# A change to a kernel

A Trainium2 kernel in raw Bass. Each change is traced through the code before it is run; then its result is given, and at the end why.

## The inputs

From the reference program:

~~~python
D_MODEL = 1024
BATCH = 1
SEQ = 512
DEPTH = 2
P_DIM = 256
D_FF = 2816
ML_HEADS = 4
ML_QK_DIM = 64
ML_V_DIM = 128
ML_CHUNK = 64
SW_Q_HEADS = 8
SW_KV_HEADS = 2
SW_HEAD_DIM = 64
WINDOW = 128
REL_BUCKETS = 32
REL_MAX_DIST = 128
EPS = 1e-6
ML_QK_W = ML_HEADS * ML_QK_DIM
ML_V_W = ML_HEADS * ML_V_DIM
SW_Q_W = SW_Q_HEADS * SW_HEAD_DIM
SW_KV_W = SW_KV_HEADS * SW_HEAD_DIM
SPLITS = (ML_QK_W, ML_QK_W, ML_V_W, ML_V_W, ML_HEADS, ML_HEADS, SW_Q_W, SW_KV_W, SW_KV_W, D_MODEL, D_MODEL)
D_IN = 2 * ML_QK_W + 2 * ML_V_W + 2 * ML_HEADS + SW_Q_W + 2 * SW_KV_W + 2 * D_MODEL
CHUNK = 128
D_MIX = D_MODEL
GMLP_HEADS = 4
GMLP_HEAD_DIM = 64
GMLP_W = GMLP_HEADS * GMLP_HEAD_DIM
SSD_HEADS = 6
SSD_HEAD_DIM = 64
SSD_W = SSD_HEADS * SSD_HEAD_DIM
SSD_GROUPS = 2
SSD_STATE = 64
SSD_CONV = 4
SSD_XBC = SSD_W + 2 * SSD_GROUPS * SSD_STATE
MLA_HEADS = 6
MLA_NOPE = 64
MLA_ROPE = 32
MLA_V = 64
MLA_W = MLA_HEADS * MLA_V
MLA_Q_RANK = 384
MLA_KV_RANK = 256
ROPE_BASE = 10000.0
def setup_inputs(seed=0):
    out = dict(first_inputs(seed))
    for name, value in second_inputs(seed + 1).items():
        if name != "x":
            out[name + "_2"] = value
    return out
def setup_inputs(seed=0):
    import zlib
    import numpy as np
    out = dict(_drawn_inputs(seed))
    spreads = {}
    factors = {'b_igate': 64.0,
     'q_norm': 6.9,
     'k_norm': 5.016,
     'sinks': 8.0,
     'ple_norm': 3.348,
     'norm_mix_g_2': 3.145,
     'gmlp_v_norm_g_2': 8.0,
     'gmlp_b_s_2': 8.0,
     'ssd_conv_b_2': 3.773,
     'ssd_norm_g_2': 18.49,
     'mla_q_norm_g_2': 8.0,
     'mla_kv_norm_g_2': 8.0,
     'norm_mlp_g_2': 2.956,
     'final_norm_g_2': 7.833,
     'ssd_d_2': 8.0}
    for name, (base, spread) in spreads.items():
        noise = np.random.default_rng([zlib.crc32(name.encode()), seed]).standard_normal(out[name].shape)
        drawn = base * np.exp(spread * noise) if base else spread * noise
        out[name] = __import__('jax').numpy.asarray(drawn.astype(out[name].dtype))
    for name, factor in factors.items():
        out[name] = (out[name] * factor).astype(out[name].dtype)
    return out
~~~

## The kernel

This version passes the check below. Parts that the changes do not touch are left out, as marked.

~~~python
from contextlib import ExitStack
import concourse.bass as bass
from concourse import mybir
F32 = mybir.dt.float32
F32R = mybir.dt.float32r
BF16 = mybir.dt.bfloat16
ALU = mybir.AluOpType
ACT = mybir.ActivationFunctionType
AX = mybir.AxisListType
P = 128
S = 512
D = 1024
KT = D // P
NT = S // P
EPS = 1e-6
# ... lines 16 to 30 left out
SSD_H = 6
MLA_H = 6
MLA_D = 96
# ... lines 34 to 36 left out
MLA_SCALE = 1.0 / float(MLA_D) ** 0.5
RAW_SLOTS = 2
SPLIT_SLOTS = 4
TILE_BANKS = 4
# ... lines 41 to 44 left out
S_FFN1, S_IN, S_GATE, S_A, S_B, S_OUT, S_FFN2, S_PLE = 0, 66, 84, 100, 104, 108, 116, 182
# ... lines 46 to 53 stand in the diff
C_PICK = C_ROT
C_SEL = C_ROT + MLA_D
CONSTS = 8 * P
TOEP = 384
TOEP_REP = P // SW_H
class Block1:
    base_slab, slabs, base_tile, tiles = 0, B1_SLABS, 0, B1_TILES
    norms, base_norm = 4, 0
class Block2:
    base_slab, slabs = 2 * B1_SLABS, B2_SLABS
    base_tile, tiles = 2 * B1_TILES, B2_TILES
# ... lines 65 to 67 left out
def at(layer, per_layer, const, i=None, step=0):
    e = const if layer is None else layer * per_layer + const
    return e if i is None else e + i * step
def program(nc, a):
    ctx = ExitStack()
    with ctx:
# ... lines 74 to 82 left out
        def sem(name):
            return ctx.enter_context(nc.semaphore(name))
# ... lines 85 to 101 left out
        tmp_all = place("tmp_all", [P, 4, S])
        tmp = [tmp_all[:, n, :] for n in range(4)]
# ... lines 104 to 106 left out
        acc = place("acc", [P, S])
        var = place("var", [P, S])
        const = place("const", [P, CONSTS])
        ones = place("ones", [P, P])
# ... lines 111 to 125 left out
        rope = place("rope", [P, S], offset=bias_at)
        region = cursor[0]
        assert region % 2048 == 0
        def at_kb(name, kb, shape, dt=F32):
            return place(name, shape, dt, offset=region + int(kb * 1024))
# ... lines 131 to 151 left out
        gate = [at_kb(f"gate{n}", kb, [P, S])
                for n, kb in enumerate((80, 82, 84, 86, 44, 46, 48, 42, 58, 60, 62, 64, 66))] + tmp[0:3]
# ... lines 154 to 159 left out
        ml = at_kb("ml", 0, [P, KT, S], F32R)
# ... lines 161 to 168 stand in the diff
        o_tok = at_kb("o_tok", 46, [P, NT, 384])
# ... lines 170 to 177 left out
        bs_now = at_kb("bs_now", 84, [2, 2, P])
# ... lines 179 to 190 stand in the diff
        out_tok = at_kb("out_tok", 0, [P, NT, D])
        assert region + 88 * 1024 <= nc.sbuf_usable_end, (region + 88 * 1024, nc.sbuf_usable_end)
        ident = const[:, C_IDENT:C_IDENT + P]
        mask_qs = const[:, C_MQS:C_MQS + P]
        mask_sq = const[:, C_MSQ:C_MSQ + P]
        tri_st = const[:, C_TRI:C_TRI + P]
        bank = [ctx.enter_context(nc.psum_tensor(f"bank{n}", [P, S], F32)) for n in range(4)]
        mb = ctx.enter_context(nc.psum_tensor("mb", [P, 4, S], F32))
        B4, B5, B6, B7 = (mb[:, n, :] for n in range(4))
        scratch = nc.dram_tensor("toeplitz_rows", [SW_H, P, TOEP], F32, kind="Internal").ap()
        names = """split_done slab_used hi_ready tile_ready tile_evacuated setup_first setup_const setup_rows setup_rel
# ... lines 202 to 208 left out
            sig_done mixed_ready p_landed p_turned pt_split sg_done half_read ple_added kr_landed
# ... lines 210 to 217 stand in the diff
        x_landed = [sem(f"x_landed{t}") for t in range(NT)]
# ... lines 219 to 221 left out
        def tiles_out(B, L, t, i=None, step=0):
            return at(L, B.tiles, B.base_tile + t + 1 + TILE_BANKS, i, step)
        def tiles_in(B, L, t, i=None, step=0):
            return at(L, B.tiles, B.base_tile + t + 1, i, step)
# ... lines 226 to 231 left out
        def _(sp):
            def load(B, L, n, view, src, i=None, step=0):
                need = sp.lower_val(at(L, B.slabs, B.base_slab + n + 1, i, step))
                sp.dma_start(view(raw[n % RAW_SLOTS]), src).wait_op(s.split_done, need, "sem-ge")\
# ... lines 236 to 245 left out
            sp.dma_start(ident, a["const_pack"][:, C_IDENT:C_IDENT + P]).then_inc(s.setup_first, 16)
# ... lines 247 to 298 left out
            with sp.Fori(0, 2) as L:
# ... lines 300 to 335 left out
                for u, (h0, heads, c0) in enumerate(((0, 6, 0), (0, 3, 64), (3, 3, 64))):
                    w = a["mla_w_kvb_2"][bass.ds(L, 1)].rearrange("l (k p) (h c) -> p (l k) h c", p=P, c=P)
                    for k in range(2):
                        dst = lambda r: r[:, k * heads * 64:(k + 1) * heads * 64].rearrange("p (h c) -> p h c", c=64)
                        src = w[:, k, h0:h0 + heads, c0:c0 + 64]
# ... lines 341 to 386 left out
        def _(pe):
# ... lines 388 to 614 left out
            def swa(L):
# ... lines 616 to 626 left out
                for h in range(ML_H):
                    rows = slice(32 * h, 32 * h + 32)
# ... lines 629 to 631 left out
                for n, u in enumerate(QK_ORDER):
# ... lines 633 to 636 left out
                    src = var[32 * u:32 * u + 32, :] if u < 4 else tmp[3][0:32, :]
# ... lines 638 to 716 left out
            def ple(L):
# ... lines 718 to 737 left out
                for half in range(2):
                    for u in range(4):
# ... lines 740 to 748 left out
                        if half:
                            last.then_inc(s.tile_ready, 2 if u == 3 else 1)
# ... lines 751 to 763 left out
            def more_in2(L, u):
                unit(Block2, L, S2_IN + u, T2_IN + u, xh, xl)
            def query_unit(L, h):
                unit(Block2, L, S2_QB + h // 2, T2_QB + h, cqh, cql, kts=3, c0=(h % 2) * P, pitch=2 * P,
                     new=h % 2 == 0)
            def gmlp(L):
# ... lines 770 to 772 left out
                pe.wait_ge(s.inv_var, norm_no(Block2, L, 0))
# ... lines 774 to 792 left out
                pe.wait_ge(s.small_landed, at(L, 5 * 16, 2 * 3 * 16 + 5 * 16))
                for k in range(2):
                    pe.matmul(mb[:, k, :], const[0:2, C_BACK:C_BACK + P], bs_now[:, k, None, :].to_broadcast([2, NT, P]),
                              start=True, stop=False)
                    for c in range(NT):
                        for par in range(2):
                            h = 2 * k + par
                            out = mb[64 * par:64 * par + 64, k, c * P:(c + 1) * P]
                            last = pe.matmul(out, gv_tok[:, c, h * 64:h * 64 + 64], ws_t[:, h, :], start=False,
# ... lines 802 to 815 stand in the diff
                    turn(B5[:, t * SSD_H:(t + 1) * SSD_H], acc[0:SSD_H, t * P:(t + 1) * P], SSD_H)
                    last = turn(B5[:, 64 + t * SSD_H:64 + (t + 1) * SSD_H], var[0:SSD_H, t * P:(t + 1) * P], SSD_H)
                last.then_inc(s.dcol_turned, 1)
                def products(j):
# ... lines 820 to 822 left out
                    for g in range(2):
                        pe.matmul(mb[:, 2 + g, c0:c0 + S - j * P], conv[64 * g:64 * g + 64, 3, j * P:(j + 1) * P],
                                  conv[64 * g:64 * g + 64, 4, j * P:S], start=True, stop=True).then_inc(s.cb_ready, 1)
                def decays(h):
                    if h == 1:
                        pe.wait_ge(s.dcol_copied, at(L, 1, 1))
                    elif h:
                        pe.wait_ge(s.sw_ready, at(L, 24, 4 * (h - 2) + 4))
                    pe.matmul(mb[:, h % 2, :], picked(h), rows_hl[64:96 + SSD_H, :], start=True, stop=True)\
                      .then_inc(s.abc_ready, 1)
# ... lines 833 to 869 stand in the diff
                        for side in range(2):
# ... lines 871 to 873 left out
                                             start=j == 0, stop=j == 3)
# ... lines 875 to 881 stand in the diff
                    pe.matmul(B7[half:half + 64, :], ones[:, 0:64], y_sq[:, k, :], start=True, stop=False)
                for half in (0, 64):
# ... lines 884 to 895 stand in the diff
                    take_slab(B, L, n)
                    h, l = wh[n % SPLIT_SLOTS], wl[n % SPLIT_SLOTS]
                    for t in range(NT):
                        if part == 0:
                            open_tile(B, L, T2_KVB + 3 + t)
                        out = bank[(B.base_tile + T2_KVB + 3 + t) % TILE_BANKS][:, part * 192:part * 192 + 192]
# ... lines 902 to 908 left out
                        if part:
                            last.then_inc(s.tile_ready, 1)
                values(0)
                values(1)
                pe.wait_ge(s.rot_done, at(L, 2, 2))
                pe.wait_ge(s.tile_evacuated, tiles_out(B, L, T2_KVB + 6))
                pe.wait_ge(s.key_rows, at(L, 1, 1))
                def logits(c):
                    h, n = c // NT, c % NT
# ... lines 918 to 924 stand in the diff
                def turned(c):
# ... lines 926 to 932 left out
                def weighted(c):
# ... lines 934 to 940 stand in the diff
                        pe.wait_ge(s.ao_done, at(L, 3, h // 2))
# ... lines 942 to 946 left out
                def pair_turned(i):
                    pe.wait_ge(s.ao_scaled, at(L, MLA_H, 2 * i + 2))
# ... lines 949 to 951 left out
# ... lines 952 to 963 stand in the diff
# ... lines 964 to 970 left out
                pe.wait_ge(s.ssd_done, at(L, 3, 3))
                for part in range(2):
                    if part:
                        pe.wait_ge(s.ao_done, at(L, 3, 3))
                    for u in range(4):
# ... lines 976 to 985 left out
                        if part:
                            last.then_inc(s.tile_ready, 1)
# ... lines 988 to 1044 left out
        def _(act):
# ... lines 1046 to 1056 left out
            def ahead(B, L, n, count, i=None, step=0):
                for k in range(count):
                    if n + k + AHEAD < B.slabs:
                        round_hi(B, L, n + k + AHEAD, i, step)
# ... lines 1061 to 1212 left out
            act.dma_start(const[:, P:CONSTS], a["const_pack"][:, P:CONSTS]).then_inc(s.setup_const, 16)
            act.dma_start(sel4[:], a["sel4"]).then_inc(s.setup_const, 16)
            def copy_x(j):
                act.activation(x_sb[:, j, :], x_banks[j], ACT.Copy).then_inc(s.setup_copied, 1)
# ... lines 1217 to 1241 left out
            def gmlp(L):
                for u in range(4):
                    act.wait_ge(s.tile_evacuated, tiles_out(Block2, L, T2_IN + u))
                    act.activation(proj2[:, u, :], proj2[:, u, :], ACT.Gelu_apprx_tanh)
                if L == 0:
                    act.dma_start(rope[:], a["rope_pack"]).then_inc(s.rope_landed, 16)
                act.drain()
                act.activation(gv_sq[:], proj2[:, 2:4, :], ACT.Square).then_inc(s.gv_squared, 1)
                ahead(Block2, L, S2_IN + 4, 2)
                act.wait_ge(s.gv_inv, at(L, 1, 1))
                act.activation(tmp[1][:], tmp[0][:], ACT.Sqrt).then_inc(s.gv_rs, 1)
                ahead(Block2, L, S2_IN + 6, 4)
# ... lines 1254 to 1260 stand in the diff
                act.activation(tmp[1][0:SSD_H, :], tmp[3][0:SSD_H, :], ACT.Exp, scale=-1.0)
# ... lines 1262 to 1278 stand in the diff
                    c0 = 2 * P if j == 3 else 0
                    for g in range(2):
                        act.wait_ge(s.cb_ready, at(L, 8, 2 * j + g + 1 if j < 2 else 8))
# ... lines 1282 to 1314 stand in the diff
                act.activation(v_tok[:, :, :, 64], ones[:, 0:NT * MLA_H].rearrange("p (t h) -> p t h", t=NT), ACT.Copy)
                act.drain()
                for t in range(NT):
                    n = T2_KVB + 3 + t
                    act.wait_ge(s.tile_ready, tiles_in(Block2, L, n))
                    act.activation(v_tok[:, t, :, 0:64],
                                   bank[(Block2.base_tile + n) % TILE_BANKS][:, 0:6 * 64].rearrange("p (h c) -> p h c", h=MLA_H),
                                   ACT.Copy, scale=small[:, 56 + t:57 + t]).then_inc(s.tile_evacuated, 1)
# ... lines 1323 to 1327 left out
                for c in range(NT * MLA_H):
# ... lines 1329 to 1333 left out
                    act.activation(prob[:, c % 4, 0:w], bank[c % TILE_BANKS][:, 0:w], ACT.Exp,
                                   bias=small[:, 32 + n:33 + n], scale=-1.0).then_inc(s.ae_ready, 1)
                    if c:
                        copied(c - 1)
                    if c == 10:
                        act.wait_ge(s.y_scaled, at(L, 1, 1))
                        act.activation(xh[:, 2:5, :], tmp_all[:, 1:4, :], ACT.Copy).then_inc(s.y_rounded, 1)
# ... lines 1341 to 1362 left out
            for j in range(4):
                act.activation(y_sb[0][:, j, :], x_sb[:, j, :], ACT.Copy, scale=last_gain(j)).then_inc(s.fin_y, 1)
            act.wait_ge(s.ss_ready, half_no(Last, None, 0, 0))
            for j in range(4, KT):
                act.wait_ge(s.tile_evacuated, tiles_out(Block2, 1, T2_MLP + 2 * (HALF2 + 8) - KT + j))
                act.activation(tmp[j - 4][:], x_sb[:, j, :], ACT.Square).then_inc(s.fin_squared, 1)
                act.activation(y_sb[1][:, j - 4, :], x_sb[:, j, :], ACT.Copy, scale=last_gain(j)).then_inc(s.fin_y, 1)
# ... lines 1370 to 1372 left out
            for t in range(NT):
                act.wait_ge(s.fin_turned, NT + t + 1)
                act.activation(out_tok[:, t, S:2 * S], bank[t][:], ACT.Copy, scale=small[:, 4 + t:5 + t]).then_inc(s.fin_scaled, 1)
        @block.vector
        def _(dve):
# ... lines 1378 to 1385 left out
            def read_tile(B, L, t, out, scale, i=None, step=0, rows=(0, P), inc=1):
                dve.wait_ge(s.tile_ready, tiles_in(B, L, t, i, step))
                r0, r1 = rows
                return dve.tensor_tensor(out, bank[(B.base_tile + t) % TILE_BANKS][r0:r1, :], scale[r0:r1, :], ALU.mult)\
                          .then_inc(s.tile_evacuated, inc)
# ... lines 1391 to 1396 left out
            def x_times_gain(j, g):
# ... lines 1398 to 1400 left out
                dve.scalar_tensor_tensor(out=xl[:, j, :], in0=x, scalar=g[:, j:j + 1],
                                         in1=xh[:, j, :].bitcast(F32), op0=ALU.mult, op1=ALU.subtract)\
# ... lines 1403 to 1409 stand in the diff
                last.then_inc(s.ss_ready, 1)
# ... lines 1411 to 1416 left out
            def norm(B, L, k, g):
# ... lines 1418 to 1426 left out
                invert(var[:], B4, 1.0 / D).then_inc(s.inv_var, 1)
# ... lines 1428 to 1430 left out
            def add_x(B, L, t, j, scale=1.0, inc=1):
                dve.wait_ge(s.tile_ready, tiles_in(B, L, t))
                dve.scalar_tensor_tensor(out=x_sb[:, j, :], in0=bank[(B.base_tile + t) % TILE_BANKS][:], scalar=scale,
                                         in1=x_sb[:, j, :], op0=ALU.mult, op1=ALU.add).then_inc(s.tile_evacuated, inc)
            dve.wait_ge(s.setup_t, 1)
            dve.tensor_copy(g_first, B7[:, 0:KT]).then_inc(s.setup_read, 1)
# ... lines 1437 to 1443 left out
            dve.tensor_copy(toep[:], B5[:, 0:TOEP]).then_inc(s.toep_row, 1)
# ... lines 1445 to 1563 left out
            def swa(L):
# ... lines 1565 to 1608 left out
                for b in range(8):
# ... lines 1610 to 1635 left out
                    src = B6[:, 0:2 * P].rearrange("p (i q) -> p i q", i=2)
# ... lines 1637 to 1695 left out
            def more_in2(L, u):
                tile = ORDER2[u]
                scaled_tile(Block2, L, 0, T2_IN + u, proj2[:, tile, :])
# ... lines 1699 to 1713 left out
            def gmlp(L):
# ... lines 1715 to 1719 left out
                invert(tmp[0][:], B4, 1.0 / (2 * P)).then_inc(s.gv_inv, 1)
                dve.wait_ge(s.ws_turned, at(L, 1, 1))
                dve.tensor_tensor(ws_t[:], B7.rearrange("p (h t) -> p h t", h=4),
                                  tri_st[:, None, :].to_broadcast([P, 4, P]), ALU.mult).then_inc(s.ws_copied, 1)
# ... lines 1724 to 1740 left out
                more_in2(L, U_DT)
                dve.drain()
                dve.wait_ge(s.small_landed, at(L, 5 * 16, 2 * 3 * 16 + 5 * 16))
                dve.tensor_scalar(tmp[2][0:SSD_H, :], proj2[0:SSD_H, 12, :], dt_now[:, 0:1], None, ALU.add)\
                   .then_inc(s.dt_pre, 1)
                dve.wait_ge(s.gm_psum, at(L, 1, 1))
                for k in range(2):
# ... lines 1748 to 1767 stand in the diff
                    dve.tensor_copy(mask16[:, 0, :], ident)
# ... lines 1769 to 1775 stand in the diff
                last.then_inc(s.xs_copied, 1)
                dve.wait_ge(s.dt_log, at(L, 1, 1))
                dve.scalar_tensor_tensor(out=var[0:SSD_H, :], in0=pre, scalar=0.0, in1=e1, op0=ALU.max, op1=ALU.add)
                dve.tensor_scalar(small[0:SSD_H, 2:3], small[0:SSD_H, 1:2], -1.0, None, ALU.mult)
                dve.drain()
                dve.tensor_scalar(tmp[0][0:SSD_H, :], var[0:SSD_H, :], small[0:SSD_H, 2:3], None, ALU.mult)
                dve.drain()
                dve.tensor_tensor_scan(acc[0:SSD_H, :], ones[0:SSD_H, 0:1].to_broadcast([SSD_H, S]), tmp[0][0:SSD_H, :], 0.0,
# ... lines 1784 to 1790 stand in the diff
                dve.drain()
                def decays(h):
                    dve.wait_ge(s.abc_ready, at(L, SSD_H, h + 1))
                    dve.tensor_tensor(tmp[h % 2][:].rearrange("p (t q) -> p t q", t=NT),
# ... lines 1795 to 1801 stand in the diff
                    dve.tensor_scalar(hi, proj2[:, 13 + k, :], g, None, ALU.mult)
                    dve.drain()
# ... lines 1804 to 1819 stand in the diff
                            o, w = ML_OFF[j], S - j * P
                            if h == 0:
# ... lines 1822 to 1885 stand in the diff
                       .then_inc(s.ssd_done, 1)
                def head_scaled(h):
                    dve.wait_ge(s.ao_ready, at(L, MLA_H, h + 1))
                    head = mb[:, 2 + h % 2, 0:NT * 65].rearrange("p (t c) -> p t c", t=NT)
                    share = small[:, 36 + 4 * (h % 2):40 + 4 * (h % 2)]
                    dve.reciprocal(share, head[:, :, 64])
                    dve.drain()
                    dve.tensor_tensor(o_tok[:, :, h * 64:h * 64 + 64], head[:, :, 0:64],
                                      share[:, :, None].to_broadcast([P, NT, 64]), ALU.mult).then_inc(s.ao_scaled, 1)
# ... lines 1895 to 1897 left out
                blocks = NT * MLA_H
                biggest(0)
                biggest(1)
# ... lines 1901 to 1907 stand in the diff
                    if c in (8, 16):
                        k = c // 8 - 1
                        split(xh[:, k, :], xl[:, k, :], proj2[:, k, :]).then_inc(s.ssd_done, 1)
# ... lines 1911 to 1960 left out
            for t in range(NT):
                dve.wait_ge(s.fin_turned, t + 1)
                src = mb[:, t, :] if t else out_tok[:, t, 0:S]
# ... lines 1964 to 1968 left out
def constants(np):
# ... lines 1970 to 1972 left out
    for half in range(2):
# ... lines 1974 to 1989 left out
    rope = np.ones((P, S), np.float32)
# ... lines 1991 to 2015 left out
~~~

## The check

Each version is built for the chip and then run in the instruction-level simulator with its race detector on. The run must end, and the outputs must be finite and agree with the reference within bounds. A version can fail by a data race, a semaphore race, a deadlock, NaN or inf, wrong values, a read of memory that it has not written, or a refusal by the build. The simulator fills memory that was never written with NaN and refuses most reads of bytes that still belong to an earlier tile.

## Change 1, to the kernel above

~~~diff
--- before.py
+++ after.py
@@ -46,8 +46,8 @@
 T_FFN1, T_IN, T_GATE, T_A, T_B, T_OUT, T_FFN2, T_PLE = 0, 52, 70, 86, 94, 102, 110, 162
 S2_IN, S2_QB, S2_KVB, S2_OUT, S2_MLP = 0, 18, 21, 24, 32
 T2_IN, T2_QB, T2_KVB, T2_OUT, T2_MLP = 0, 18, 24, 31, 39
-ORDER2 = [0, 1, 2, 3, 7, 8, 9, 10, 11, 12, 4, 5, 6, 13, 14, 15, 16, 17]
-U_DT, U_Z, U_C = 9, 10, 13
+ORDER2 = [0, 1, 2, 3, 7, 8, 9, 10, 11, 12, 13, 14, 15, 16, 17, 4, 5, 6]
+U_DT, U_C, U_Z = 9, 10, 15
 R_FFN1, R_MIX, R_FFN2, R_PLE, R_MLOUT, R_QN, R_KN, R1 = 0, 8, 16, 24, 32, 36, 37, 38
 Q_MIX, Q_MLP, Q_CQ, Q_CKV, Q_SSD, Q_GV, Q_CB, Q_CW, R2 = 0, 8, 16, 19, 21, 24, 26, 31, 51
 C_IDENT, C_ROT, C_DUP0, C_DUP1, C_MQS, C_MSQ, C_TRI, C_BACK = [P * n for n in range(8)]
@@ -161,8 +161,8 @@
         gate_sg = at_kb("gate_sg", 0, [P, KT, S])
         ple_sb = at_kb("ple_sb", 16, [P, S])
         proj2 = at_kb("proj2", 0, [P, 18, S])
-        q96 = [at_kb(f"q96_{h}", kb, [MLA_D, S]) for h, kb in enumerate((72, 74, 4, 6, 8, 10))]
-        k96 = at_kb("k96", 12, [MLA_D, MLA_H, S])
+        q_all = [at_kb(f"q_all{h}", kb, [P, S]) for h, kb in enumerate((72, 74, 4, 6, 8, 10))]
+        k_all = at_kb("k_all", 12, [P, MLA_H, S])
         conv = at_kb("conv", 36, [P, 5, S])
         xs_tok = at_kb("xs_tok", 46, [P, NT, 384])
         v_tok = at_kb("v_tok", 81, [P, NT, MLA_H, 65])
@@ -179,12 +179,13 @@
         cb_g0 = at_kb("cb0", 72, [P, 1280])
         cb_g1 = [at_kb(f"cb1_{j}", kb, [P, S - j * P]) for j, kb in enumerate((4, 6, 87, 7.5))]
         cb = [[cb_g0[:, ML_OFF[j]:ML_OFF[j] + S - j * P] for j in range(NT)], [c[:] for c in cb_g1]]
-        sd_w = at_kb("sd_w", 77, [P, 1280])
+        sd_w = [at_kb("sd_w0", 77, [P, 1280]), at_kb("sd_w1", 72, [P, 1280])]
         sd_p = [at_kb("sd_p0", 82, [P, 1280]), place("sd_p1", [P, 1280], offset=bias_at + 2048)]
         y_sq = at_kb("y_sq", 77, [P, 3, S])
         c_sq = at_kb("c_sq", 14, [P, 5, S])
         k_rot = at_kb("k_rot", 26, [P, S])
-        swapped = [at_kb(f"swapped{n}", 28 + 2 * n, [P, S]) for n in range(2)]
+        swapped = at_kb("swapped", 28, [P, S])
+        y_root = [at_kb(f"y_root{n}", 32 + 2 * n, [P, S]) for n in range(2)]
         prob = at_kb("prob", 60, [P, 4, S])
         prob_t = at_kb("prob_t", 52, [P, 4, S])
         y_sb = [at_kb("y_sb0", 32, [P, 4, S]), at_kb("y_sb1", 76, [P, 4, S])]
@@ -210,8 +211,8 @@
             gv_squared gv_ss gv_inv gv_rs gv_normed gv_turned gv_copied ws_landed ws_turned ws_copied
             gm_psum gm_done conv_done conv_silu z_silu xs_turned xs_copied
             dt_pre dt_log dt_rows_done dcol_turned dcol_copied cb_ready cb_copied abc_ready abc_copied sw_ready
-            sp_ready y_psum y_done y_squared y_ss y_inv y_rs y_bc y_bc_read y_scaled y_rounded ssd_done
-            c_squared c_ss c_inv c_rs c_bc c_scaled c_split rope_landed small_landed acc_made rk_psum rot_done
+            sp_ready y_psum y_added y_done y_squared y_ss y_inv y_rs y_scaled y_rounded ssd_done
+            c_squared c_ss c_inv c_rs c_split rope_landed small_landed rk_psum rot_done
             key_rows al_ready am_ready ae_ready at_ready at_copied ao_ready ao_scaled ot_ready ao_done
             fin_squared fin_y fin_turned fin_copied fin_scaled stored""".split()
         sm = {n: sem(n) for n in names}
@@ -802,14 +803,14 @@
                                              stop=c == NT - 1)
                 last.then_inc(s.gm_psum, 1)
             def ssd(L):
-                more_in2(L, U_Z)
+                more_in2(L, U_C)
                 pe.wait_ge(s.conv_silu, at(L, 1, 1))
                 pe.wait_ge(s.gm_done, at(L, 1, 1))
                 for t in range(NT):
                     for k in range(3):
                         last = turn(mb[:, t, k * P:(k + 1) * P], conv[:, k, t * P:(t + 1) * P])
                 last.then_inc(s.xs_turned, 1)
-                more_in2(L, U_Z + 1)
+                more_in2(L, U_C + 1)
                 pe.wait_ge(s.dt_rows_done, at(L, 1, 1))
                 pe.wait_ge(s.xs_copied, at(L, 1, 1))
                 for t in range(NT):
@@ -833,37 +834,34 @@
                 products(0)
                 pe.wait_ge(s.rows_split, at(L, 1, 3))
                 decays(0)
-                more_in2(L, U_Z + 2)
+                more_in2(L, U_C + 2)
                 decays(1)
                 products(1)
-                more_in2(L, U_C)
+                more_in2(L, U_C + 3)
                 products(2)
                 products(3)
                 for i in range(3):
-                    if i < 2:
-                        more_in2(L, U_C + 1 + 2 * i)
-                        decays(2 * i + 2)
-                        decays(2 * i + 3)
-                        more_in2(L, U_C + 2 + 2 * i)
+                    if i == 0:
+                        more_in2(L, U_C + 4)
+                        decays(2)
+                        decays(3)
+                        more_in2(L, U_Z)
+                    elif i == 1:
+                        pe.wait_ge(s.c_squared, at(L, 1, 1))
+                        for k in range(3):
+                            pe.matmul(B7[0:64, :], ones[:, 0:64], c_sq[:, k, :], start=k == 0, stop=k == 2)
+                        for k in range(2):
+                            last = pe.matmul(B7[64:P, :], ones[:, 0:64], c_sq[:, 3 + k, :], start=k == 0, stop=k == 1)
+                        last.then_inc(s.c_ss, 1)
+                        more_in2(L, U_Z + 1)
+                        decays(4)
+                        decays(5)
+                        more_in2(L, U_Z + 2)
+                        pe.wait_ge(s.c_inv, at(L, 1, 1))
                     else:
-                        pe.wait_ge(s.c_squared, at(L, 1, 1))
-                        pe.wait_ge(s.y_done, at(L, 3, 1))
-                        for k in range(3):
-                            pe.matmul(B6[0:64, :], ones[:, 0:64], c_sq[:, k, :], start=k == 0, stop=k == 2)
-                        for k in range(2):
-                            last = pe.matmul(B6[64:P, :], ones[:, 0:64], c_sq[:, 3 + k, :], start=k == 0, stop=k == 1)
-                        last.then_inc(s.c_ss, 1)
                         pe.wait_ge(s.c_split, at(L, 1, 1))
-                        for h in range(4):
-                            query_unit(L, h)
-                        pe.wait_ge(s.c_rs, at(L, 1, 1))
-                        pe.wait_ge(s.sw_ready, at(L, 24, 24))
-                        for g in range(2):
-                            rows = slice(64 * g, 64 * g + 64)
-                            last = pe.matmul(mb[:, g, :],
-                                             const[rows, C_IDENT + 64 * g:C_IDENT + 64 * g + 1].to_broadcast([64, P]),
-                                             tmp[2][rows, :], start=True, stop=True)
-                        last.then_inc(s.c_bc, 1)
+                        query_unit(L, 0)
+                        pe.wait_ge(s.y_added, at(L, 3, 1))
                     pe.wait_ge(s.sp_ready, at(L, 24, 8 * i + 8))
                     for j in range(NT):
                         o = ML_OFF[j]
@@ -875,7 +873,7 @@
                     last.then_inc(s.y_psum, 1)
             def mla(L):
                 B = Block2
-                for h in range(4, MLA_H):
+                for h in range(1, 4):
                     query_unit(L, h)
                 pe.wait_ge(s.y_squared, at(L, 1, 1))
                 for half, k in ((0, 0), (64, 2)):
@@ -884,12 +882,14 @@
                     last = pe.matmul(B7[half:half + 64, :], ones[half:half + 64, 0:64], y_sq[half:half + 64, 1, :],
                                      start=False, stop=True)
                 last.then_inc(s.y_ss, 1)
+                for h in range(4, MLA_H):
+                    query_unit(L, h)
                 for i in range(3):
                     unit(B, L, S2_KVB, T2_KVB + i, ckh, ckl, kts=2, c0=i * P, pitch=3 * P, new=i == 0)
-                pe.wait_ge(s.c_scaled, at(L, 1, 1))
-                pe.wait_ge(s.acc_made, at(L, 1, 1))
+                pe.wait_ge(s.c_rs, at(L, 1, 1))
+                pe.wait_ge(s.sw_ready, at(L, 24, 24))
                 for t in range(NT):
-                    last = pe.matmul(B4[:, t:t + 1], tmp[2][64:65, t * P:(t + 1) * P], ones[64:65, 0:1], start=True, stop=True)
+                    last = pe.matmul(B4[:, t:t + 1], var[64:65, t * P:(t + 1) * P], ones[64:65, 0:1], start=True, stop=True)
                 last.then_inc(s.rk_psum, 1)
                 def values(part):
                     n = S2_KVB + 1 + part
@@ -918,7 +918,7 @@
                     if c >= TILE_BANKS:
                         pe.wait_ge(s.ae_ready, at(L, 24, c - TILE_BANKS + 1))
                     out = bank[c % TILE_BANKS]
-                    pe.matmul(out[:, 0:(n + 1) * P], q96[h][:, n * P:(n + 1) * P], k96[:, h, 0:(n + 1) * P],
+                    pe.matmul(out[:, 0:(n + 1) * P], q_all[h][:, n * P:(n + 1) * P], k_all[:, h, 0:(n + 1) * P],
                               start=True, stop=False)
                     pe.matmul(out[:, n * P:(n + 1) * P], mask16[:, 0, :], mask16[:, 1, :], start=False, stop=True)\
                       .then_inc(s.al_ready, 1)
@@ -934,7 +934,7 @@
                     h, n = c // NT, c % NT
                     pe.wait_ge(s.at_copied, at(L, 24, c + 1))
                     if c == 0:
-                        pe.wait_ge(s.y_bc_read, at(L, 1, 1))
+                        pe.wait_ge(s.y_inv, at(L, 1, 1))
                     if n == 0 and h >= 2:
                         pe.wait_ge(s.ao_scaled, at(L, MLA_H, h - 1))
                     if n == 0 and h >= 3 and h % 2:
@@ -952,12 +952,6 @@
                 blocks = NT * MLA_H
                 for c in range(3):
                     logits(c)
-                pe.wait_ge(s.y_rs, at(L, 1, 1))
-                for g in range(2):
-                    rows = slice(64 * g, 64 * g + 64)
-                    last = pe.matmul(mb[:, 2 + g, :], const[rows, C_IDENT + 64 * g:C_IDENT + 64 * g + 1].to_broadcast([64, P]),
-                                     tmp[0][rows, :], start=True, stop=True)
-                last.then_inc(s.y_bc, 1)
                 for c in range(blocks):
                     if c + 3 < blocks:
                         logits(c + 3)
@@ -1254,7 +1248,7 @@
             def ssd(L):
                 act.wait_ge(s.conv_done, at(L, 1, 1))
                 act.activation(conv[:], conv[:], ACT.Silu).then_inc(s.conv_silu, 1)
-                ahead(Block2, L, S2_IN + U_Z, 1)
+                ahead(Block2, L, S2_IN + U_C, 1)
                 act.wait_ge(s.dt_pre, at(L, 1, 1))
                 act.activation(tmp[3][0:SSD_H, :], tmp[2][0:SSD_H, :], ACT.Abs)
                 act.drain()
@@ -1262,17 +1256,18 @@
                 act.activation(small[0:SSD_H, 1:2], dt_now[:, 1:2], ACT.Exp)
                 act.drain()
                 act.activation(tmp[3][0:SSD_H, :], tmp[1][0:SSD_H, :], ACT.Ln, bias=1.0).then_inc(s.dt_log, 1)
-                ahead(Block2, L, S2_IN + U_Z + 1, 1)
+                ahead(Block2, L, S2_IN + U_C + 1, 1)
                 def weights(h):
                     act.wait_ge(s.abc_copied, at(L, SSD_H, h + 1))
+                    w = sd_w[h == SSD_H - 1]
                     for j in range(NT):
                         if h:
-                            act.wait_ge(s.sp_ready, at(L, 24, 4 * h - 3 + j))
+                            act.wait_ge(s.sp_ready, at(L, 24, 4 * h - 3 + j if h < SSD_H - 1 else 4 * 3))
                         o = ML_OFF[j]
-                        last = act.activation(sd_w[:, o:o + P], tmp[h % 2][:, j * P:(j + 1) * P], ACT.Exp,
+                        last = act.activation(w[:, o:o + P], tmp[h % 2][:, j * P:(j + 1) * P], ACT.Exp,
                                               bias=a_col[:, j, h:h + 1])
                         if j < NT - 1:
-                            last = act.activation(sd_w[:, o + P:o + S - j * P], mb[:, h % 2, (j + 1) * P:S], ACT.Exp,
+                            last = act.activation(w[:, o + P:o + S - j * P], mb[:, h % 2, (j + 1) * P:S], ACT.Exp,
                                                   bias=a_col[:, j, h:h + 1])
                         last.then_inc(s.sw_ready, 1)
                 def products(j):
@@ -1282,33 +1277,38 @@
                         act.activation(cb[g][j], mb[:, 2 + g, c0:c0 + S - j * P], ACT.Copy).then_inc(s.cb_copied, 1)
                 products(0)
                 weights(0)
-                ahead(Block2, L, S2_IN + U_Z + 2, 1)
+                ahead(Block2, L, S2_IN + U_C + 2, 1)
                 products(1)
-                ahead(Block2, L, S2_IN + U_Z + 3, 1)
-                act.wait_ge(s.tile_evacuated, tiles_out(Block2, L, T2_IN + U_Z + 2))
-                act.activation(proj2[:, 4:7, :], proj2[:, 4:7, :], ACT.Silu).then_inc(s.z_silu, 1)
+                ahead(Block2, L, S2_IN + U_C + 3, 1)
                 products(2)
                 products(3)
                 for h in range(SSD_H):
                     if h < SSD_H - 1:
                         weights(h + 1)
-                    if h == 3:
+                    if h == 2:
                         act.wait_ge(s.tile_evacuated, tiles_out(Block2, L, T2_IN + U_C + 4))
                         act.activation(c_sq[:], proj2[:, 13:18, :], ACT.Square).then_inc(s.c_squared, 1)
-                    ahead(Block2, L, S2_IN + U_C + 1 + h, 1)
+                    ahead(Block2, L, S2_IN + U_C + 4 + h, 1)
                     if h == 4:
                         act.wait_ge(s.c_inv, at(L, 1, 1))
-                        act.activation(tmp[2][:], tmp[2][:], ACT.Sqrt).then_inc(s.c_rs, 1)
-                act.wait_ge(s.c_bc, at(L, 1, 1))
-                act.activation(var[:], B5, ACT.Copy).then_inc(s.c_scaled, 1)
+                        for half in (slice(0, 64), slice(64, P)):
+                            act.activation(tmp[3][half, :], tmp[2][0:64, :], ACT.Sqrt)
+                        for half in (slice(0, 64), slice(64, P)):
+                            last = act.activation(var[half, :], tmp[2][64:P, :], ACT.Sqrt)
+                        last.then_inc(s.c_rs, 1)
+                        act.wait_ge(s.tile_evacuated, tiles_out(Block2, L, T2_IN + U_Z + 2))
+                        act.activation(proj2[:, 4:7, :], proj2[:, 4:7, :], ACT.Silu).then_inc(s.z_silu, 1)
             def mla(L):
-                act.wait_ge(s.y_done, at(L, 3, 3))
+                act.wait_ge(s.y_done, at(L, 1, 1))
                 act.activation(y_sq[:], conv[:, 0:3, :], ACT.Square).then_inc(s.y_squared, 1)
                 ahead(Block2, L, S2_QB + 2, 1)
                 act.wait_ge(s.rot_done, at(L, 2, 1))
-                act.activation(k96[64:MLA_D, :, :], k_rot[64:MLA_D, None, :].to_broadcast([32, MLA_H, S]), ACT.Copy)\
+                act.activation(k_all[64:P, :, :], k_rot[64:P, None, :].to_broadcast([64, MLA_H, S]), ACT.Copy)\
                    .then_inc(s.key_rows, 1)
                 act.wait_ge(s.y_inv, at(L, 1, 1))
+                for g in range(2):
+                    for half in (slice(0, 64), slice(64, P)):
+                        act.activation(y_root[g][half, :], tmp[0][64 * g:64 * g + 64, :], ACT.Sqrt)
                 act.activation(tmp[0][:], tmp[0][:], ACT.Sqrt).then_inc(s.y_rs, 1)
                 act.wait_ge(s.rk_psum, at(L, 1, 1))
                 act.activation(small[:, 56:56 + NT], B4[:, 0:NT], ACT.Copy)
@@ -1403,7 +1403,9 @@
                    .then_inc(s.xl_ready, 1)
             def sum_half(B, L, k, half):
                 dve.wait_ge(s.sq_ready, half_no(B, L, k, half))
-                last = dve.tensor_reduce((acc, var)[half][:], tmp_all[:].rearrange("p j t -> p t j"), AX.X, ALU.add)
+                dve.tensor_tensor(tmp_all[:, 0:2, :], tmp_all[:, 0:2, :], tmp_all[:, 2:4, :], ALU.add)
+                dve.drain()
+                last = dve.tensor_tensor((acc, var)[half][:], tmp[0][:], tmp[1][:], ALU.add)
                 if half:
                     dve.drain()
                     last = dve.tensor_tensor(acc[:], acc[:], var[:], ALU.add)
@@ -1748,20 +1750,11 @@
                     last = dve.tensor_tensor(proj2[:, k, :], mb[:, k, :], proj2[:, k, :], ALU.mult)
                 last.then_inc(s.gm_done, 1)
             def query_scale(L):
-                dve.wait_ge(s.rope_landed, 16)
-                dve.wait_ge(s.c_bc, at(L, 1, 1))
-                dve.scalar_tensor_tensor(out=acc[:], in0=B4, scalar=-MLA_SCALE, in1=rope[:], op0=ALU.mult, op1=ALU.mult)\
-                   .then_inc(s.acc_made, 1)
+                dve.wait_ge(s.c_rs, at(L, 1, 1))
+                dve.scalar_tensor_tensor(out=acc[:], in0=tmp[3][:], scalar=-MLA_SCALE, in1=rope[:], op0=ALU.mult, op1=ALU.mult)
                 dve.drain()
             def query(L, h):
-                rows, again = slice(64, MLA_D), slice(MLA_D, P)
-                t, other = T2_QB + h, swapped[h % 2]
-                src = bank[(Block2.base_tile + t) % TILE_BANKS]
-                dve.wait_ge(s.tile_ready, tiles_in(Block2, L, t))
-                dve.tensor_tensor(other[rows, :], src[again, :], acc[again, :], ALU.mult)
-                dve.tensor_tensor(q96[h][:], src[0:MLA_D, :], acc[0:MLA_D, :], ALU.mult).then_inc(s.tile_evacuated, 1)
-                dve.drain()
-                dve.tensor_tensor(q96[h][rows, :], q96[h][rows, :], other[rows, :], ALU.add)
+                read_tile(Block2, L, T2_QB + h, q_all[h][:], acc)
             def ssd(L):
                 if L == 0:
                     dve.wait_ge(s.setup_const, 2 * 16)
@@ -1769,7 +1762,7 @@
                     dve.tensor_scalar(mask16[:, 1, :], mask_qs, -1.0, None, ALU.mult)
                 pre, e1 = tmp[2][0:SSD_H, :], tmp[3][0:SSD_H, :]
                 dve.memset(rows_hl[64:P, :].bitcast(F32), 0.0)
-                more_in2(L, U_Z)
+                more_in2(L, U_C)
                 dve.wait_ge(s.xs_turned, at(L, 1, 1))
                 for t in range(NT):
                     last = dve.tensor_copy(xs_tok[:, t, :], mb[:, t, 0:384])
@@ -1784,7 +1777,7 @@
                                        ALU.mult, ALU.add).then_inc(s.dt_rows_done, 1)
                 dve.drain()
                 split_rows(acc[0:SSD_H, :], SSD_H, 1.0)
-                more_in2(L, U_Z + 1)
+                more_in2(L, U_C + 1)
                 dve.wait_ge(s.dcol_turned, at(L, 1, 1))
                 dve.tensor_scalar(a_col[:].rearrange("p t h -> p (t h)"), B5[:, 0:NT * SSD_H], -1.0, None, ALU.mult)
                 dve.tensor_copy(dt_col[:].rearrange("p t h -> p (t h)"), B5[:, 64:64 + NT * SSD_H]).then_inc(s.dcol_copied, 1)
@@ -1795,7 +1788,6 @@
                                       mb[:, h % 2, :].rearrange("p (t q) -> p t q", t=NT),
                                       mask_sq[:, None, :].to_broadcast([P, NT, P]), ALU.add).then_inc(s.abc_copied, 1)
                 def latent(k):
-                    more_in2(L, U_C + k)
                     hi, lo = (cqh[:, k, :], cql[:, k, :]) if k < 3 else (ckh[:, k - 3, :], ckl[:, k - 3, :])
                     g = p2[:, L * R2 + Q_CQ + k:L * R2 + Q_CQ + k + 1]
                     dve.drain()
@@ -1804,16 +1796,14 @@
                     return dve.scalar_tensor_tensor(out=lo, in0=proj2[:, 13 + k, :], scalar=g, in1=hi.bitcast(F32),
                                                     op0=ALU.mult, op1=ALU.subtract)
                 decays(0)
-                more_in2(L, U_Z + 2)
+                latent(0)
+                latent(1)
+                more_in2(L, U_C + 2)
                 decays(1)
-                latent(0)
+                latent(2)
+                more_in2(L, U_C + 3)
+                latent(3)
                 for i in range(3):
-                    if i == 2:
-                        dve.wait_ge(s.c_ss, at(L, 1, 1))
-                        dve.tensor_scalar(tmp[2][0:64, :], B6[0:64, :], 1.0 / 384, EPS, ALU.mult, ALU.add)
-                        dve.tensor_scalar(tmp[2][64:P, :], B6[64:P, :], 1.0 / 256, EPS, ALU.mult, ALU.add)
-                        dve.drain()
-                        dve.reciprocal(tmp[2][:], tmp[2][:]).then_inc(s.c_inv, 1)
                     for side in range(2):
                         h = 2 * i + side
                         for j in range(NT):
@@ -1822,64 +1812,71 @@
                                 dve.wait_ge(s.cb_copied, at(L, 8, 2 * j + 2))
                             dve.wait_ge(s.sw_ready, at(L, 24, 4 * h + j + 1))
                             dve.scalar_tensor_tensor(out=sd_p[side][:, o:o + w], in0=cb[h // 3][j], scalar=dt_col[:, j, h:h + 1],
-                                                     in1=sd_w[:, o:o + w], op0=ALU.mult, op1=ALU.mult).then_inc(s.sp_ready, 1)
-                    if i < 2:
-                        decays(2 * i + 2)
-                        decays(2 * i + 3)
-                        latent(2 * i + 1)
-                        last = latent(2 * i + 2)
-                        if i:
-                            last.then_inc(s.c_split, 1)
+                                                     in1=sd_w[h == SSD_H - 1][:, o:o + w], op0=ALU.mult, op1=ALU.mult).then_inc(s.sp_ready, 1)
+                    if i == 0:
+                        decays(2)
+                        decays(3)
+                        more_in2(L, U_C + 4)
+                        latent(4).then_inc(s.c_split, 1)
+                        more_in2(L, U_Z)
+                    elif i == 1:
+                        dve.wait_ge(s.c_ss, at(L, 1, 1))
+                        dve.tensor_scalar(tmp[2][0:64, :], B7[0:64, :], 1.0 / 384, EPS, ALU.mult, ALU.add)
+                        dve.tensor_scalar(tmp[2][64:P, :], B7[64:P, :], 1.0 / 256, EPS, ALU.mult, ALU.add)
+                        dve.drain()
+                        dve.reciprocal(tmp[2][:], tmp[2][:]).then_inc(s.c_inv, 1)
+                        more_in2(L, U_Z + 1)
+                        decays(4)
+                        decays(5)
+                        more_in2(L, U_Z + 2)
                     else:
+                        key_rotary(L)
                         query_scale(L)
                         query(L, 0)
                     dve.wait_ge(s.y_psum, at(L, 3, i + 1))
-                    if i == 0:
-                        dve.wait_ge(s.z_silu, at(L, 1, 1))
                     dve.scalar_tensor_tensor(out=conv[:, i, :], in0=conv[:, i, :], scalar=d_skip_now[:, i:i + 1],
-                                             in1=mb[:, 2 + i % 2, :], op0=ALU.mult, op1=ALU.add)
-                    dve.drain()
-                    dve.tensor_tensor(conv[:, i, :], proj2[:, 4 + i, :], conv[:, i, :], ALU.mult).then_inc(s.y_done, 1)
-                query(L, 1)
+                                             in1=mb[:, 2 + i % 2, :], op0=ALU.mult, op1=ALU.add).then_inc(s.y_added, 1)
+                dve.drain()
+                dve.wait_ge(s.z_silu, at(L, 1, 1))
+                dve.tensor_tensor(conv[:, 0:3, :], proj2[:, 4:7, :], conv[:, 0:3, :], ALU.mult).then_inc(s.y_done, 1)
+            def key_rotary(L):
+                rows, again = slice(64, MLA_D), slice(MLA_D, P)
+                dve.wait_ge(s.rope_landed, 16)
+                dve.tensor_tensor(k_rot[rows, :], proj2[rows, 12, :], rope[rows, :], ALU.mult)
+                dve.tensor_tensor(swapped[rows, :], proj2[again, 12, :], rope[again, :], ALU.mult)
+                dve.drain()
+                dve.tensor_tensor(k_rot[again, :], k_rot[rows, :], swapped[rows, :], ALU.add)
+                dve.drain()
+                dve.tensor_tensor(k_rot[rows, :], k_rot[rows, :], swapped[rows, :], ALU.add).then_inc(s.rot_done, 1)
             def mla(L):
                 B = Block2
-                rows, again = slice(64, MLA_D), slice(MLA_D, P)
-                for h in range(2, 4):
+                for h in range(1, 4):
                     query(L, h)
-                dve.tensor_tensor(k_rot[rows, :], proj2[rows, 12, :], rope[rows, :], ALU.mult)
-                dve.drain()
-                dve.tensor_tensor(swapped[0][rows, :], proj2[again, 12, :], rope[again, :], ALU.mult)
-                dve.drain()
-                dve.tensor_tensor(k_rot[rows, :], k_rot[rows, :], swapped[0][rows, :], ALU.add).then_inc(s.rot_done, 1)
-                dve.drain()
+                dve.wait_ge(s.y_ss, at(L, 1, 1))
+                dve.tensor_scalar(tmp[0][:], B7, 1.0 / 192, EPS, ALU.mult, ALU.add)
+                dve.drain()
+                dve.reciprocal(tmp[0][:], tmp[0][:]).then_inc(s.y_inv, 1)
                 for h in range(4, MLA_H):
                     query(L, h)
-                dve.wait_ge(s.c_scaled, at(L, 1, 1))
                 for i in range(3):
                     t = T2_KVB + i
                     src = bank[(B.base_tile + t) % TILE_BANKS]
                     dve.wait_ge(s.tile_ready, tiles_in(B, L, t))
-                    dve.tensor_tensor(k96[0:64, 2 * i, :], src[0:64, :], var[0:64, :], ALU.mult)
-                    dve.tensor_tensor(k96[0:64, 2 * i + 1, :], src[64:P, :], var[64:P, :], ALU.mult)\
+                    dve.tensor_tensor(k_all[0:64, 2 * i, :], src[0:64, :], var[0:64, :], ALU.mult)
+                    dve.tensor_tensor(k_all[0:64, 2 * i + 1, :], src[64:P, :], var[64:P, :], ALU.mult)\
                        .then_inc(s.tile_evacuated, 1)
                 dve.drain().then_inc(s.rot_done, 1)
-                dve.wait_ge(s.y_ss, at(L, 1, 1))
-                dve.tensor_scalar(tmp[0][:], B7, 1.0 / 192, EPS, ALU.mult, ALU.add)
-                dve.drain()
-                dve.reciprocal(tmp[0][:], tmp[0][:]).then_inc(s.y_inv, 1)
                 def biggest(c):
                     n = c % NT
                     dve.wait_ge(s.al_ready, at(L, 24, c + 1))
                     dve.tensor_reduce(small[:, 32 + n:33 + n], bank[c % TILE_BANKS][:, 0:(n + 1) * P], AX.X, ALU.min)\
                        .then_inc(s.am_ready, 1)
                 def scan_scaled():
-                    dve.wait_ge(s.y_bc, at(L, 1, 1))
-                    for k, scale in ((0, B6), (2, B7), (1, tmp[0][:])):
-                        last = dve.scalar_tensor_tensor(out=tmp[1 + k][:], in0=conv[:, k, :], in1=scale, op0=ALU.mult,
+                    dve.wait_ge(s.y_rs, at(L, 1, 1))
+                    for k, scale in enumerate((y_root[0], tmp[0], y_root[1])):
+                        last = dve.scalar_tensor_tensor(out=tmp[1 + k][:], in0=conv[:, k, :], in1=scale[:], op0=ALU.mult,
                                                         scalar=p2[:, L * R2 + Q_SSD + k:L * R2 + Q_SSD + k + 1], op1=ALU.mult)
-                        if k == 2:
-                            last.then_inc(s.y_bc_read, 1)
-                    dve.drain().then_inc(s.y_scaled, 1)
+                    last.then_inc(s.y_scaled, 1)
                 def scan_split():
                     dve.wait_ge(s.y_rounded, at(L, 1, 1))
                     dve.tensor_tensor(xl[:, 2:5, :], tmp_all[:, 1:4, :], xh[:, 2:5, :].bitcast(F32), ALU.subtract)\
@@ -1901,7 +1898,7 @@
                 for c in range(blocks):
                     if c + 2 < blocks:
                         biggest(c + 2)
-                    if c == 0:
+                    if c == 2:
                         scan_scaled()
                     if c == 14:
                         scan_split()
~~~

### Trace

1. Hunks in order.
 - `ORDER2`: z tiles 4..6 move to units 15..17, latent tiles 13..17 to units 10..14. `U_DT` stays 9.
 - Buffers: `q_all`/`k_all` have 128 rows; `sd_w1` at 72 KB; one `swapped` at 28; `y_root` at 32 and 34.
 - Semaphores: `y_added` is new; `y_bc`, `y_bc_read`, `c_bc`, `c_scaled`, `acc_made` go.
 - PE `ssd`: new unit order, `c_ss` moves to B7, waits on `c_inv` and `y_added`.
 - PE `mla`: query order, `rk_psum` from `var[64:65]`, full-row logits, broadcast matmuls removed.
 - ACT: `weights` picks a buffer, Square at h==2, roots copied to both halves, Silu late, `y_root`.
 - DVE: `sum_half` as adds, `query` one op, `key_rotary` earlier, `y_done` once, `scan_scaled` at c==2.

2. Unit order. Does each tile exist before its reader? DVE runs units 10, 11, `decays(0)`, `latent(0)`, `latent(1)`, unit 12, `decays(1)`, `latent(2)`, unit 13, `latent(3)`. At i=0 it runs unit 14 and `latent(4)`, then 15; at i=1, 16 and 17. Unit 10+k gives tile 13+k, always before `latent(k)`, whose first op is a drain. PE issues units 10..17 in the same order. ACT `ahead` arguments are 10, 11, 12, 13, then `U_C + 4 + h` = 14..19, then 20: no gap and no repeat. The load lines that use `ORDER2` are left out.

3. `sd_w1` covers 72..77 KB, exactly `cb_g0`. Is `cb_g0` still read when head 5's weights are written? Readers are heads with `h // 3 == 0`, that is 0..2. `weights(5)` waits for `sp_ready` 4*3 = 12, the end of head 2. Closed. For h=4, j=3 the wait is 16, head 3's last product, so `sd_w0` is free. DVE reads `sd_w[h == SSD_H - 1]` after `sw_ready` 4*5+j+1, the matching buffer. `q_all0` at 72 is written by DVE's `query(L, 0)` after its own head 5 products.

4. B7 has several uses. Could `c_ss` land on products not yet copied? Products(3), g=1, is in `mb[:, 3]`. PE waits `c_squared`, which ACT issues at h==2, after all eight `cb_copied`. Then y_psum of i=1 also targets `mb[:, 2 + 1]`. Before it stands `pe.wait_ge(s.c_inv, ...)`, and DVE's reciprocal follows its two reads of B7. Closed. For i=2, B6 is reused after `y_added` reaches 1, the read of i=0. `y_ss` into B7 follows `y_squared`, hence `y_done`, hence all `y_added`. The Trainium skill's PSUM page wants engines kept apart by bank and quadrant; each pair here has such a wait.
 The `c_ss` groups write rows 0:64 and 64:128, different quadrants, so their start flags do not clear each other.

5. Does i=1 deadlock? PE waits `c_squared`; ACT reaches it after `weights(3)`, which needs `abc_copied` 4 (DVE at i=0) and `sp_ready` 9..12 (DVE head 2), plus evacuation of unit 14 (DVE at i=0). DVE head 2 needs `sw_ready` 12, from `weights(2)`. Head 3 needs 16, from `weights(3)`. Then DVE waits `c_ss`, which PE supplies. PE's decays(4) and (5) need `sw_ready` 12 and 16. ACT `weights(4)` needs `abc_copied` 5 and `sp_ready` 16; `weights(5)` needs 6. All arrive.
 At i=2 DVE needs `sw_ready` 24 and then `c_rs`; ACT gives both at h==4 after `c_inv`, already given. Silu waits for unit 17's evacuation, done by DVE at i=1. DVE waits `z_silu` only after the third `y_added`. No cycle.

6. `mla` waits. PE does queries 1..3 (tiles 19..21, which need 15..17 evacuated), then waits `y_squared`. ACT needs `y_done`, which needs nothing from those queries. Queries 4, 5 need tiles 18, 19 evacuated: DVE `query(0)` and `query(1)`. KVB tiles 24..26 need 20..22; DVE does 20 and 21 before waiting `y_ss`, and 22 after, and PE has sent `y_ss` first. Closed. `AHEAD` is not printed. With four slots, a value of 3 makes `ahead(19)` need slab 18 used up, shown by slab 19's first matmul in `query_unit(2)`, which PE reaches without anything later from ACT.

7. Late writes over `proj2`. `k_rot` is tile 13 (26 KB), `swapped` is 14, `y_root` are 16 and 17. ACT Square reads 13..17, and DVE has waited `c_ss` behind it before `key_rotary`. Latents are DVE's own earlier reads. `k_all` at 12..24 covers z tile 6 and `c_sq`; ACT writes it after `y_done`, which is behind the z read and `c_ss`. `q_all4` and `q_all5` at 8..12 cover z tiles 4, 5, read by DVE before. Tile 12 at 24..26 stays intact for `key_rotary`.

8. Is every row of `k_all` written? Rows 0:64 come from the three KVB tiles. Rows 64:128 come from `k_rot[64:P, ...]`; `k_rot[again]` gets the sum first, then `k_rot[rows]`, with drains between. The increment of `rot_done` is on the last one. The logits now sum q1·k + q2·k over rows 64:96 and 96:128, equal to the former (q1+q2)·k. Two-input ops have both inputs starting at 64 or both at 96, so the Vector page's quadrant hazard is absent.

9. Scales. `tmp[3]` gets the query root from `tmp[2][0:64]` in both halves, and `var` gets the latent KV root in both. `acc` = root × −scale × rope, as before. `rope_landed` is waited in `key_rotary`, earlier on DVE. `rk_psum` reads `var[64:65]` after `c_rs`; B4 is free after `sw_ready` 24. Does writing all of `var` hit the dt rows? PE's turns of `var[0:SSD_H]` precede `dcol_copied`, which precedes decays(1). Closed.

10. Is `y_root` right by head group? B7 rows 0:64 hold group 0 (k=0 and the low half of k=1). Rows 64:128 hold group 1. `y_root[g]` copies group g to both halves; for k=1 `tmp[0]` has each group in place. The list `(y_root[0], tmp[0], y_root[1])` matches k=0,1,2. The in-place Sqrt of `tmp[0]` comes after the four reads in ACT's FIFO. `scan_scaled` writes `tmp[1..3]`; the last PE readers of `tmp` rows were removed. ACT waits `y_scaled` at c==10, DVE gives it at c==2.
 With `y_bc` gone, `weighted(0)` waits `y_inv`, behind DVE's last read of B7.

11. `sum_half`: columns 0:2 += 2:4, a drain, then the sum of `tmp[0]` and `tmp[1]`: the same four terms. ACT refills `tmp` after `ss_ready`, which is now on a later op that follows every read.
 `y_added` precedes the joint multiply with a drain, so `conv[:, 2]` is landed. `y_done` now counts 1 per layer and both printed users agree.

12. Latents are written earlier. Their addresses are left out. In printed lines gmlp's readers end by `gm_psum`, which DVE has waited. The last latent now precedes the z units' reads of `xh`/`xl`; no printed line places it there, so no fault is shown.

13. No fault was found. The riskiest new access is ACT's write of `sd_w1` over `cb_g0`, closed by `4 * h - 3 + j if h < SSD_H - 1 else 4 * 3`; next is the shared B7, closed by the PE wait on `c_inv`. The forecast is that the version passes, with a remainder of doubt for unprinted placements.

Verdict before the run: it passes the check (chance of passing: 85 in 100).

### Result

The version failed with a data race.

~~~text
RaceCondition: Single-core race (core 0)
WRITE(tmp_all_70) without proper synchronization with prior op READ(tmp_all_70) which is Activation instruction #842, but this WRITE is only synchronized with Activation instructions through #838.
Prior Instruction I-15197 : ACT Activation out=[dt.float32@y_root0_177_set+32768:[[512, 64], [1, 512]]] in=[dt.float32@tmp_all_70_set:[[2048, 64], [1, 512]], 0, 1, 0] func=ActivationFunctionType.Sqrt 
Current Instruction I-15200 : ACT Activation out=[dt.float32@tmp_all_70_set:[[2048, 128], [1, 512]]] in=[dt.float32@tmp_all_70_set:[[2048, 128], [1, 512]], 0, 1, 0] func=ActivationFunctionType.Sqrt  update:S[y_rs]++1
~~~

## Trying a fix

The WRITE in the message is I-15200, ACT's in-place Sqrt of `tmp[0]` that raises `y_rs`. The prior READ is I-15197, ACT #842: its output starts at 32768 = 64 * 512 in `y_root0`, so it is the copy of group 0 into rows 64 to 127, reading `tmp[0][0:64]`. The write is ordered only behind ACT instructions through #838. After `act.wait_ge(s.y_inv, ...)` the change adds four reads of `tmp[0]`, and no wait or drain stands before the old in-place Sqrt. Step 10 took ACT's FIFO for that order; issue order does not show that the reads have finished. A repair that leaves the in-place Sqrt after them must complete all four before the overwrite. One `act.drain()` after both loops does so. The `c_rs` roots read `tmp[2]` and write `tmp[3]` and `var`, so they need none.

~~~diff
--- before.py
+++ after.py
@@ -1310,4 +1310,5 @@
                     for half in (slice(0, 64), slice(64, P)):
                         act.activation(y_root[g][half, :], tmp[0][64 * g:64 * g + 64, :], ACT.Sqrt)
+                act.drain()
                 act.activation(tmp[0][:], tmp[0][:], ACT.Sqrt).then_inc(s.y_rs, 1)
                 act.wait_ge(s.rk_psum, at(L, 1, 1))
~~~

The drain completes the four root reads before `tmp[0]` is overwritten, and `y_rs` still follows every root write. It waits only for earlier ACT work, whose needs are already met, so it adds no cycle, no count and no space. The printed rotary writes, `sum_half` and `scan_scaled` have their drains or waits. The remaining risk is a second fault hidden behind this one, most likely over left-out placements or in the later attention blocks. Chance of passing: 85 in 100.

The patched version passed the check.

The run confirms the cause and the cure: with `act.drain()` ahead of the in-place Sqrt the patched version passes, though it was not run on a chip. The drain really orders the four reads before the overwrite; whether a chip needs it is not shown. The patch keeps the whole change. The printed code shows no second place that needs the same repair.

## Why change 1 failed

The deciding rule comes from the message: place in ScalarE's program does not by itself order a later compute write behind an earlier compute read of the same bytes. Before the change `act.wait_ge(s.y_inv, at(L, 1, 1))` was enough, because ScalarE did not read `tmp[0]` between that wait and the overwrite.

Harm on a chip is unclear. The Trainium skill's ScalarE page says that back-to-back ACTIVATEs overlap by about 93 ns, while its PSUM page calls the queue strict FIFO. Chip behaviour: not run.

The trace in hindsight. Step 10 went wrong. It reached the deciding pair and closed it with "The in-place Sqrt of `tmp[0]` comes after the four reads in ACT's FIFO", taking queue order for completion.

The diff itself showed the gap. Its added lines read `tmp[0][64 * g:64 * g + 64, :]`, and the unchanged line right below them writes `tmp[0][:]`. The question to ask of that unchanged line was whether the wait above it still covered every earlier reader; the patched version puts the drain exactly there.

Step 13 then ranked `sd_w1` and B7 as the riskiest accesses, although the in-place write had the weakest closing argument. Step 6 also leaned on a supposed value of 3 for `AHEAD`, which is not printed, so its remark on slab look-ahead proved nothing.

When a change inserts compute reads of a buffer on ScalarE ahead of a later ScalarE compute overwrite of the same bytes, look for a drain or a semaphore wait between the last read and the overwrite; under this checker ScalarE's queue order does not close the pair.
